# A change to a kernel

A Trainium2 kernel in raw Bass for eight cores. Each change is traced through the code before it is run; then its result is given, and at the end why.

## The inputs

From the reference program:

~~~python
D_MODEL = 1024
BATCH = 2
SEQ = 8192
DEPTH = 1
PLE_DIM = 256
D_MIX = D_MODEL
RET_HEADS = 4
RET_HEAD_DIM = 128
RET_WIDTH = RET_HEADS * RET_HEAD_DIM
RET_CHUNK = 128
MLA_HEADS = 8
MLA_NOPE_DIM = 64
MLA_ROPE_DIM = 32
MLA_QK_DIM = MLA_NOPE_DIM + MLA_ROPE_DIM
MLA_V_DIM = 64
MLA_Q_LORA = 384
MLA_KV_LORA = 256
Q_BLOCK = 128
IN_COLS = 4 * RET_WIDTH + MLA_Q_LORA + MLA_KV_LORA + MLA_ROPE_DIM
D_FF = ((8 * D_MODEL // 3 + 255) // 256) * 256
ROPE_BASE = 10000.0
EPS = 1e-6
def setup_inputs(seed: int = 0) -> dict:
    key = jax.random.key(seed)
    ks = jax.random.split(key, 24)
    L = DEPTH
    def nrm(k, shape, fan_in):
        return jax.random.normal(k, shape, jnp.float32) * (fan_in ** -0.5)
    def gain(k, shape):
        return 1.0 + 0.05 * jax.random.normal(k, shape, jnp.float32)
    return {
        "x": jax.random.normal(ks[0], (BATCH, SEQ, D_MODEL), jnp.float32),
        "p": jax.random.normal(ks[1], (DEPTH, BATCH, SEQ, PLE_DIM), jnp.float32),
        "positions": jnp.broadcast_to(jnp.arange(SEQ, dtype=jnp.int32)[None], (BATCH, SEQ)),
        "pre_mix_norm": gain(ks[2], (L, D_MODEL)),
        "w_in": nrm(ks[3], (L, D_MODEL, IN_COLS), D_MODEL),
        "ret_gn_w": gain(ks[4], (L, RET_WIDTH)),
        "mla_q_norm": gain(ks[5], (L, MLA_Q_LORA)),
        "w_uq": nrm(ks[6], (L, MLA_Q_LORA, MLA_HEADS * MLA_QK_DIM), MLA_Q_LORA),
        "mla_kv_norm": gain(ks[7], (L, MLA_KV_LORA)),
        "w_ukv": nrm(ks[8], (L, MLA_KV_LORA, MLA_HEADS * (MLA_NOPE_DIM + MLA_V_DIM)), MLA_KV_LORA),
        "w_o": nrm(ks[9], (L, D_MIX, D_MODEL), D_MIX),
        "post_mix_norm": gain(ks[10], (L, D_MODEL)),
        "pre_ffn_norm": gain(ks[11], (L, D_MODEL)),
        "w_gate": nrm(ks[12], (L, D_MODEL, D_FF), D_MODEL),
        "w_up": nrm(ks[13], (L, D_MODEL, D_FF), D_MODEL),
        "w_down": nrm(ks[14], (L, D_FF, D_MODEL), D_FF),
        "post_ffn_norm": gain(ks[15], (L, D_MODEL)),
        "w_ple_proj": nrm(ks[16], (L, PLE_DIM, D_MODEL), PLE_DIM),
        "ple_norm": gain(ks[17], (L, D_MODEL)),
        "w_ple_gate": nrm(ks[18], (L, D_MODEL, D_MODEL), D_MODEL),
        "b_ple_gate": 0.02 * jax.random.normal(ks[19], (L, D_MODEL), jnp.float32),
    }
~~~

## The kernel

This version passes the check below. Parts that the changes do not touch are left out, as marked.

~~~python
import contextlib
import math
import numpy as np
import concourse.bass as bass
import concourse.mybir as mybir
from concourse.bass_utils import run_bass_kernel_spmd
F32 = mybir.dt.float32
BF16 = mybir.dt.bfloat16
I32 = mybir.dt.int32
AF = mybir.ActivationFunctionType
ALU = mybir.AluOpType
D = 1024
S = 8192
NBLK = 64
NG = 8
NCH = 16
NOWN = 16
INC = 2720
DFF = 2816
NFC = 22
EPS = 1e-6
PI = math.pi
RET_LOGG = [math.log(1.0 - 2.0 ** (-5.0 - h)) for h in range(4)]
SM_SCALE = 1.0 / math.sqrt(96.0)
ACOLS = 53184
class Arena:
    def __init__(self, tile, ncols):
        self.t = tile
        self.n = ncols
        self.top = 0
    def f32(self, cols):
        off = self.top
        self.top += cols
        assert self.top <= self.n, ("arena overflow", self.top, self.n)
        return self.t[:, off:off + cols]
    def bf(self, cols):
        return self.f32((cols + 1) // 2).bitcast(BF16)[:, 0:cols]
    def i32(self, cols):
        return self.f32(cols).bitcast(I32)
class Chain:
    def __init__(self, e, sem, start=0):
        self.e = e
        self.sem = sem
        self.n = start
    def mark(self, ins):
        ins.then_inc(self.sem, 1)
        self.n += 1
    def settle(self):
        self.e.wait_ge(self.sem, self.n)
def build_program():
    nc = bass.Bass("TRN2", target_bir_lowering=False)
    def din(name, shape, dt=F32):
        return nc.dram_tensor(name, shape, dt, kind="ExternalInput").ap()
    x_all = din("x_all", [S, D])
    x_turned = din("x_turned", [NCH, 128, 8, 512])
    p_own = din("p_own", [NOWN * 128, 256])
    pos_all = din("pos_all", [128, NBLK], I32)
    chunk_end = din("chunk_end", [128, 8])
    before = din("before", [128, 8])
    amask = din("amask", [128, 8 * 128])
    rope_inv = din("rope_inv", [128, 80])
    pre_mix_norm = din("pre_mix_norm", [128, 8])
    w_in = din("w_in", [D, INC])
    ret_gn_w = din("ret_gn_w", [512])
    mla_q_norm = din("mla_q_norm", [384])
    w_uq = din("w_uq", [384, 768])
# ... lines 67 to 79 left out
    out = nc.dram_tensor("out", [NOWN * 128, D], F32, kind="ExternalOutput").ap()
    hs = nc.dram_tensor("hs", [NOWN * 128, D], F32, kind="Internal").ap()
    hnd = nc.dram_tensor("hnd", [NOWN * 128, D], BF16, kind="Internal").ap()
    end = nc.dram_tensor("end", [NOWN * 128, D], F32, kind="Internal").ap()
    es = contextlib.ExitStack()
    def sem(name):
        return es.enter_context(nc.semaphore(name))
    A = Arena(es.enter_context(nc.sbuf_tensor("arena", [128, ACOLS], F32))[:, :], ACOLS)
    PS = es.enter_context(nc.psum_tensor("ps", [128, 4096], F32))[:, :]
    banks = [PS[:, i * 512:(i + 1) * 512] for i in range(8)]
# ... lines 90 to 111 left out
    KT_A = A.bf(S)
# ... lines 113 to 121 left out
    XT = [A.bf(4096).rearrange("p (k t) -> p k t", k=8) for _ in range(2)]
    XS = [A.f32(1024) for _ in range(2)]
# ... lines 124 to 128 left out
    KB = [A.bf(512) for _ in range(4)]
    VE0 = [A.bf(512) for _ in range(2)]
    VE = [None] + [A.bf(512) for _ in range(3)]
    VM = [A.bf(512) for _ in range(2)]
    qb = A.bf(512)
    qkT = A.bf(1024)
    PT = A.bf(512)
    yn = A.f32(512)
    SGT = [A.f32(512) for _ in range(2)]
    ro = A.bf(512)
    CS = [A.f32(640) for _ in range(2)]
    TA, TB = QT1[:, 0:320], QT2[:, 0:320]
    TC_, TD = A.f32(320), A.f32(320)
    TI = TC_.bitcast(I32)
# ... lines 143 to 179 left out
    NB = NBLK
# ... lines 181 to 197 left out
    w_ukv3 = w_ukv_sb.rearrange("p (k n) -> p k n", k=2)
    wkv4 = w_ukv_sb.rearrange("p (k t n) -> p k t n", k=2, t=2)
    w_uq_sb = A.t[:, m_attw + 1024:m_attw + 2560].bitcast(BF16)
    wq4 = w_uq_sb.rearrange("p (k h d) -> p k h d", k=3, h=8)
    cs = A.t[:, m_attw + 2560:m_attw + 4608]
    m_am = m_attw + 4608 + 3 * 2624 + 4096 + 2048
    am = A.t[:, m_am:m_am + 512].bitcast(BF16)
    pad = A.t[:, m_ph12:m_ph12 + 2048].rearrange("p (b c) -> p b c", b=NOWN)
    def ve_of(n):
        return VE0[(n // 4) % 2] if n % 4 == 0 else VE[n % 4]
    def sp_stage1(e):
        e.dma_start(out=inv80, in_=rope_inv).then_inc(d_misc, 16)
        e.dma_start(out=pmn, in_=pre_mix_norm).then_inc(d_misc, 16)
# ... lines 211 to 213 left out
        for k in range(8):
            if k >= NST0:
                j = k - NST0
                e.wait_ge(a_w if j % 2 == 0 else v_w, j // 2 + 1)
            e.dma_start(out=stg0[k % NST0], in_=w_in_src[:, k, :]).then_inc(d_w0[k % NST0], 16)
            if k in (2, 5):
                for n in (0, 1) if k == 2 else (2, 3):
                    if n >= 2:
                        e.wait_ge(a_sx, n - 1)
                    e.dma_start(out=XS[n % 2], in_=x_all[n * 128:(n + 1) * 128, :]).then_inc(d_x[n % 2], 16)
        e.dma_start(out=kvn, in_=mla_kv_norm.rearrange("(k p) -> p k", p=128), allow_slow_non_contiguous=True).then_inc(d_an, 16)
        e.dma_start(out=qn, in_=mla_q_norm.rearrange("(k p) -> p k", p=128), allow_slow_non_contiguous=True).then_inc(d_an, 16)
        e.dma_start(out=gnw, in_=ret_gn_w.rearrange("(k p) -> p k", p=128), allow_slow_non_contiguous=True).then_inc(d_pf, 16)
        e.dma_start(out=pfn, in_=pre_ffn_norm.rearrange("(k p) -> p k", p=128), allow_slow_non_contiguous=True).then_inc(d_pf, 16)
        for n in range(4, NB):
            e.wait_ge(a_sx, n - 1)
            e.dma_start(out=XS[n % 2], in_=x_all[n * 128:(n + 1) * 128, :]).then_inc(d_x[n % 2], 16)
    def pe_stage1(e):
        e.wait_ge(g_const, 1)
        def proj(n, c0, ncols, bank):
            xt = XT[(n // 4) % 2]
            t = slice((n % 4) * 128, (n % 4 + 1) * 128)
            for kc in range(8):
                ins = e.matmul(bank[:, 0:ncols], lhsT=xt[:, kc, t], rhs=w_in3[:, kc, c0:c0 + ncols], start=(kc == 0), stop=(kc == 7))
            return ins
# ... lines 239 to 284 left out
        def update(n):
            c, s = n // 4, n % 4
            e.wait_ge(g_kb, n + 1)
            e.wait_ge(v_ve, n + 1)
            if s == 0 and c >= 1:
                e.wait_ge(v_R, c)
            for h in range(4):
                hs_ = slice(h * 128, (h + 1) * 128)
                ins = e.matmul(banks[4][:, hs_], lhsT=KB[s][:, hs_], rhs=ve_of(n)[:, hs_], start=(s == 0 and h == 0), stop=(s == 3 and h == 3))
            if s >= 1:
                e.wait_ge(a_vm, 3 * c + s)
                for h in range(4):
                    hs_ = slice(h * 128, (h + 1) * 128)
                    ins = e.matmul(banks[5][:, hs_], lhsT=KB[s][:, hs_], rhs=VM[s % 2][:, hs_], start=(s == 1 and h == 0), stop=(s == 3 and h == 3))
            ins.then_inc(p_u, 1)
# ... lines 300 to 313 left out
        def retained(c):
            e.wait_ge(a_tk, c + 1)
            e.wait_ge(v_pt, c + 1)
            e.wait_ge(v_R, c + 1)
            for h in range(4):
                hs_ = slice(h * 128, (h + 1) * 128)
                e.matmul(banks[7][:, hs_], lhsT=PT[:, hs_], rhs=VE0[c % 2][:, hs_], start=True, stop=False)
                ins = e.matmul(banks[7][:, hs_], lhsT=qkT[:, hs_], rhs=Rsel[:, hs_], start=False, stop=True)
            ins.then_inc(p_y, 1)
        def turn_qk(c):
            t6 = banks[6].bitcast(BF16)
            if c >= 1:
                e.wait_ge(a_tc, c)
            e.wait_ge(g_qb, c + 1)
            e.wait_ge(g_kb, 4 * c + 1)
            for h in range(4):
                e.transpose(out=t6[:, h * 128:(h + 1) * 128], in_=qb[:, h * 128:(h + 1) * 128], identity=ident)
            for h in range(4):
                ins = e.transpose(out=t6[:, 512 + h * 128:512 + (h + 1) * 128], in_=KB[0][:, h * 128:(h + 1) * 128], identity=ident)
            ins.then_inc(p_tq, 1)
        def inner(c):
            e.wait_ge(v_ck, 4 * c + 2)
            e.wait_ge(a_qk, c + 1)
            for h in range(4):
                hs_ = slice(h * 128, (h + 1) * 128)
                ins = e.matmul(banks[0][:, hs_], lhsT=qkT[:, 512 + h * 128:512 + (h + 1) * 128], rhs=qkT[:, hs_], start=True, stop=True)
            ins.then_inc(p_s, 1)
        def turn_cq(c):
            t6 = banks[6].bitcast(BF16)
            e.wait_ge(a_qk, c + 1)
            e.wait_ge(v_cqn, c + 1)
            for k in range(3):
                ins = e.transpose(out=t6[:, k * 128:(k + 1) * 128], in_=cqn[:, k * 128:(k + 1) * 128], identity=ident)
            ins.then_inc(p_tcq, 1)
        def turn_out(c):
            t6 = banks[6].bitcast(BF16)
            e.wait_ge(a_cq, min(c + 2, NCH))
            e.wait_ge(g_ro, c + 1)
            for h in range(4):
                ins = e.transpose(out=t6[:, h * 128:(h + 1) * 128], in_=ro[:, h * 128:(h + 1) * 128], identity=ident)
            ins.then_inc(p_tro, 1)
        e.wait_ge(d_xT[0], 16)
        for kc in range(8):
            e.wait_ge(a_w if kc % 2 == 0 else v_w, kc // 2 + 1)
            for b, (c0, ncols) in enumerate(((512, 512), (1024, 512), (2432, 288), (0, 512))):
                ins = e.matmul(banks[b][:, 0:ncols], lhsT=XT[0][:, kc, 0:128], rhs=w_in3[:, kc, c0:c0 + ncols], start=(kc == 0), stop=(kc == 7))
# ... lines 360 to 401 left out
        def squares(n):
            e.wait_ge(d_x[n % 2], 16 * (n // 2 + 1))
            e.activation(out=XS[n % 2], in_=XS[n % 2], func=AF.Square, accum_out=xss[:, n:n + 1]).then_inc(a_sx, 1)
        def tables(c):
            t = CS[c % 2]
            e.wait_ge(g_trig, c + 1)
            if c >= 2:
                e.wait_ge(v_rk, 4 * c - 4)
                e.wait_ge(v_rq, c - 1)
                e.wait_ge(g_kr, c - 1)
            e.activation(out=t[:, 0:320], in_=TD, func=AF.Sin, scale=-2 * PI)
            e.activation(out=t[:, 320:640], in_=TC_, func=AF.Sin, scale=-2 * PI).then_inc(a_trig, 1)
        def deviation(c):
            e.wait_ge(v_st, c + 1)
            e.activation(out=xsd[:, 4 * c:4 * c + 4], in_=xv[:, 4 * c:4 * c + 4], func=AF.Sqrt).then_inc(a_sd, 1)
# ... lines 417 to 487 left out
    def dve_stage1(e):
# ... lines 489 to 512 left out
        def row_scale(c):
            q = slice(4 * c, 4 * c + 4)
            e.wait_ge(a_sd, c + 1)
            e.reciprocal(out=xr[:, q], in_=xsd[:, q]).then_inc(v_xr, 1)
        def rope_products(src, t, s, T1, T2):
            s4 = src.rearrange("p (h a d) -> p h a d", h=4, a=2)
            b4 = T2.rearrange("p (h a d) -> p h a d", h=4, a=2)
            C = t[:, s * 80:s * 80 + 64]
            Sn = t[:, 320 + s * 80:320 + s * 80 + 64]
            e.tensor_tensor(out=T1.rearrange("p (h d) -> p h d", h=8), in0=src.rearrange("p (h d) -> p h d", h=8),
                            in1=C.unsqueeze(1).to_broadcast([128, 8, 64]), op=ALU.mult)
            e.scalar_tensor_tensor(out=b4[:, :, 0, :], in0=s4[:, :, 1, :], scalar=-1.0, in1=Sn.unsqueeze(1).to_broadcast([128, 4, 64]), op0=ALU.mult, op1=ALU.mult)
            return e.tensor_tensor(out=b4[:, :, 1, :], in0=s4[:, :, 0, :], in1=Sn.unsqueeze(1).to_broadcast([128, 4, 64]), op=ALU.mult)
        def group_stats(c):
            e.wait_ge(p_y, c + 1)
            if c >= 1:
                e.wait_ge(v_yn, c)
            cv.settle()
            for h in range(4):
                cv.mark(e.bn_stats(out=gnst[:, h * 6:(h + 1) * 6], in_=banks[7][:, h * 128:(h + 1) * 128]))
            cv.settle()
            for h in range(4):
                cv.mark(e.bn_aggr(out=gnst[:, 24 + 2 * h:26 + 2 * h], in_=gnst[:, h * 6:(h + 1) * 6]))
            cv.settle()
            e.tensor_tensor(out=gnst[:, 32:36], in0=gnst[:, 24:32].rearrange("p (h t) -> p h t", h=4)[:, :, 1], in1=geps[c % 2], op=ALU.add).then_inc(v_gn, 1)
        def group_norm(c):
            e.wait_ge(a_gn, c + 1)
            cv.mark(e.reciprocal(out=gnst[:, 40:44], in_=gnst[:, 36:40]))
            if c >= 1:
                e.wait_ge(g_ro, c)
            cv.settle()
            for h in range(4):
                ins = e.tensor_scalar(out=yn[:, h * 128:(h + 1) * 128], in0=banks[7][:, h * 128:(h + 1) * 128],
                                      scalar1=gnst[:, 24 + 2 * h:25 + 2 * h], scalar2=gnst[:, 40 + h:41 + h], op0=ALU.subtract, op1=ALU.mult)
            ins.then_inc(v_yn, 1)
        def carry_on(c):
            e.wait_ge(p_u, 4 * c + 4)
            e.wait_ge(g_T, c + 1)
            if c >= 1:
                e.wait_ge(p_y, c)
            e.tensor_tensor(out=Rsel, in0=Tt, in1=banks[5], op=ALU.add)
            e.tensor_tensor(out=Rst, in0=Tt, in1=banks[4], op=ALU.add).then_inc(v_R, 1)
# ... lines 555 to 559 left out
        for n in range(NB):
# ... lines 561 to 601 left out
            if s == 2:
# ... lines 603 to 609 left out
                e.tensor_tensor(out=PT.rearrange("p (h c) -> p h c", h=4), in0=banks[0].rearrange("p (h c) -> p h c", h=4),
                                in1=cmask.unsqueeze(1).to_broadcast([128, 4, 128]), op=ALU.mult).then_inc(v_pt, 1)
            if s == 3 and c + 1 < NCH:
                row_scale(c + 1)
# ... lines 614 to 622 left out
        for kc in range(2):
            e.tensor_scalar(out=w_ukv3[:, kc, :], in0=w_ukv3[:, kc, :], scalar1=kvn[:, kc:kc + 1], scalar2=None, op0=ALU.mult)
        for kc in range(3):
            cv.mark(e.tensor_scalar(out=wq4[:, kc, :, 0:96], in0=wq4[:, kc, :, 0:96], scalar1=qn[:, kc:kc + 1], scalar2=None, op0=ALU.mult))
        cv.settle()
        for kc in range(3):
            e.tensor_copy(out=wq4[:, kc, :, 96:112], in_=wq4[:, kc, :, 80:96])
            e.tensor_copy(out=wq4[:, kc, :, 112:128], in_=wq4[:, kc, :, 64:80])
    def pool_stage1(e):
# ... lines 632 to 669 left out
        def rope_key(c):
# ... lines 671 to 674 left out
            C = t[:, 0:320].rearrange("p (s d) -> p s d", s=4)[:, :, 64:80]
# ... lines 676 to 690 left out
            e.tensor_tensor(out=k5[:, :, :, 1, :], in0=a4[:, :, 1, :].unsqueeze(2).to_broadcast([128, 4, 2, 16]),
                            in1=b4[:, :, 1, :].unsqueeze(2).to_broadcast([128, 4, 2, 16]), op=ALU.add).then_inc(g_kr, 1)
        def gated(c):
            e.wait_ge(v_yn, c + 1)
            e.wait_ge(a_sg, c + 1)
            if c >= 1:
                e.wait_ge(p_tro, c)
            e.tensor_tensor(out=ro, in0=yn, in1=SGT[c % 2], op=ALU.mult).then_inc(g_ro, 1)
# ... lines 699 to 742 left out
        e.wait_ge(a_sd, NCH)
        e.dma_start(out=am, in_=amask).then_inc(d_am, 16)
        gated(NCH - 1)
    with nc.Block() as stage1:
# ... lines 747 to 751 left out
    A.top = m_ph12
# ... lines 753 to 763 left out
    VS = [v.rearrange("p (b d) -> p b d", b=NBLK) for v in (V_0, V_1, V_2)]
    KT_B = A.bf(S)
    QT = A.bf(2 * 2048)
    QT3 = QT.rearrange("p (a t) -> p a t", a=2)
    assert A.top == m_am
    A.f32(512)
    am3 = am.rearrange("p (i q) -> p i q", i=8)
    PTS = [A.bf(1024) for _ in range(4)]
    OS = A.bf(NOWN * 128).rearrange("p (b d) -> p b d", b=NOWN)
    rden = A.f32(4)
    KTS = [KT_A, KT_B, w_o_sb]
    E4 = m_E
    assert m_E6 - m_E >= 7 * 1408
    wg3 = A.t[:, m_carry:m_carry + 11264].bitcast(BF16).rearrange("p (k n) -> p k n", k=8)
    wu3 = A.t[:, E4:E4 + 11264].bitcast(BF16).rearrange("p (k n) -> p k n", k=8)
    w_o_src = w_o.rearrange("(k p) n -> p k n", p=128)
    wg_src = w_gate.rearrange("(k p) n -> p k n", p=128)
    wu_src = w_up.rearrange("(k p) n -> p k n", p=128)
    d_wo, d_wg, d_wu, g_wo = sem("d_wo"), sem("d_wg"), sem("d_wu"), sem("g_wo")
    d_kr, g_ones, a_it, v_mk = [sem("d_kr%d" % i) for i in range(2)], sem("g_ones"), sem("a_it"), sem("v_mk")
    p_it, v_it, p_sc, a_exp, p_pv, v_on = sem("p_it"), sem("v_it"), sem("p_sc"), sem("a_exp"), sem("p_pv"), sem("v_on")
    steps = []
    for h in range(8):
        for g in range(NG):
            for kc in range(2 * g + 2):
                steps.append((h, g, kc))
    NT = len(steps)
    PER = NT // 8
    def first_step(h, g):
        return PER * h + g * (g + 1)
    def width(t):
        h, g, kc = steps[t]
        return 128 if kc == 2 * g + 1 else 256
    def diagonal(t):
        h, g, kc = steps[t]
        return kc >= 2 * g
    def needed_at(it):
        kind, h, i = it
        if kind == "q":
            return first_step(h, 2 * i) - 3
        t = first_step(2 * h, i // 2) + i
        return t - 3 if kind == "k" else t + 1
    order = []
    for hp in range(4):
        start = 0 if hp == 0 else PER * (2 * hp - 1)
        for c in range(16):
            if c % 4 == 0:
                order.append((needed_at(("q", 2 * hp, c // 4)), start, ("q", 2 * hp, c // 4)))
            order += [(needed_at((kind, hp, c)), start, (kind, hp, c)) for kind in "kv"]
        order += [(needed_at(("q", 2 * hp + 1, c)), PER * 2 * hp, ("q", 2 * hp + 1, c)) for c in range(4)]
        for g in range(NG):
            t = first_step(2 * hp + 1, g + 1) + 2
            order.append((t + 24, t, ("o", hp, g)))
    order.sort(key=lambda o: (o[0], o[1]))
    items = [("q", 0, 0), ("k", 0, 0), ("v", 0, 0), ("k", 0, 1), ("v", 0, 1)]
    PRO = len(items)
    waiting = [o for o in order if o[2] not in items]
    items_at = [[] for _ in range(NT + 4)]
    since = 9
    for t in range(NT + 4):
        since += 1
        for _ in range(2):
            able = [o for o in waiting if o[1] <= t]
            if not able:
                break
            need, start, it = able[0]
            busy = t < NT and (diagonal(t) or (t + 1 < NT and diagonal(t + 1)))
            pace = 2 if it[0] == "o" or need < t + 14 or it[1] in (3, 6, 7) else 3
            if need <= t + 2 or t >= NT or (since >= pace and not busy):
                waiting.remove(able[0])
                items_at[t].append(len(items))
                items.append(it)
                since = 0
            else:
                break
    assert not waiting
    NIT = len(items)
    by_act = [w for w in range(PRO) if items[w][0] == "v"]
    count = [w + 1 - len([x for x in by_act if x <= w]) for w in range(NIT)]
    place = {it: count[w] for w, it in enumerate(items)}
    MADE = max(w for it, w in place.items() if it[0] != "o")
    KV_MADE = max(w for w, it in enumerate(items) if it[0] in "kv") + 1
    def bank_of(w):
        return banks[w] if w < PRO else banks[7]
    def last(t):
        h, g, kc = steps[t]
        return kc == 2 * g + 1
    def sp_stage2(e):
        for i in range(2):
            e.dma_start(out=KTS[i + 1][64:128, :], in_=KT_A[64:128, :]).then_inc(d_kr[i], 16)
    def pool_stage2(e):
        for v in VS:
            ins = e.memset(v[:, :, 64:65], 1.0)
        ins.then_inc(g_ones, 1)
        e.wait_ge(p_pv, 6 * PER)
        for k in range(0, 8, 4):
            e.dma_start(out=w_o3[:, k:k + 4, :], in_=w_o_src[:, k:k + 4, :]).then_inc(d_wo, 16)
# ... lines 861 to 867 left out
        ins.then_inc(g_wo, 1)
        e.wait_ge(v_it, MADE)
        for k in range(5, 8):
            e.dma_start(out=wg3[:, k, :], in_=wg_src[:, k, :]).then_inc(d_wg, 16)
        for k in range(4):
            e.dma_start(out=wu3[:, k, :], in_=wu_src[:, k, :]).then_inc(d_wu, 16)
        e.wait_ge(p_pv, 7 * PER)
        for k in range(4, 7):
            e.dma_start(out=wu3[:, k, :], in_=wu_src[:, k, :]).then_inc(d_wu, 16)
    def pe_stage2(e):
        seen = [0]
        def made(w):
            if w > seen[0]:
                e.wait_ge(v_it, w)
                seen[0] = w
        def item(w):
            kind, h, i = items[w]
            if w > PRO:
                made(count[w - 1])
            if kind == "o":
                e.wait_ge(v_on, 8 * (2 * h + 1) + i + 1)
            ps = bank_of(w)
            if kind == "k":
                for kc in range(2):
                    ins = e.matmul(ps, lhsT=wkv4[:, kc, 0, 128 * h:128 * h + 128], rhs=ck3[:, kc, i * 512:(i + 1) * 512], start=(kc == 0), stop=(kc == 1))
            elif kind == "v":
                for j in range(4):
                    t = slice((4 * i + j) * 128, (4 * i + j + 1) * 128)
                    for kc in range(2):
                        ins = e.matmul(ps[:, j * 128:(j + 1) * 128], lhsT=ck3[:, kc, t], rhs=wkv4[:, kc, 1, 128 * h:128 * h + 128], start=(kc == 0), stop=(kc == 1))
            elif kind == "o":
                for b in range(2):
                    ins = e.transpose(out=ps.bitcast(BF16)[:, b * 128:(b + 1) * 128], in_=OS[:, 2 * i + b, :], identity=ident)
            else:
                for kc in range(3):
                    ins = e.matmul(ps, lhsT=wq4[:, kc, h, :], rhs=cq3[:, kc, i * 512:(i + 1) * 512], start=(kc == 0), stop=(kc == 2))
            ins.then_inc(p_it, 1)
        def scores(t):
            h, g, kc = steps[t]
            made(place[("q", h, g // 2)])
            made(place[("k", h // 2, kc)])
            if t in (PER, 2 * PER):
                e.wait_ge(d_kr[h - 1], 16)
            if t >= 3:
                e.wait_ge(a_exp, t - 2)
            ps = pairs[t % 3]
            n = width(t)
            q = slice((g + 1) * 256 - n, (g + 1) * 256)
            for j in range(4):
                blk = 4 * kc + j
                ins = e.matmul(ps[:, j * n:(j + 1) * n], lhsT=KTS[h % 3][:, blk * 128:(blk + 1) * 128], rhs=QT3[:, h % 2, q], start=True, stop=True)
            ins.then_inc(p_sc, 1)
        def values(t):
            h, g, kc = steps[t]
            r = 8 * h + g
            if kc == 0 and r >= 1:
                e.wait_ge(v_on, r)
            if ("v", h // 2, kc) not in [items[w] for w in by_act]:
                made(place[("v", h // 2, kc)])
            if t + 4 >= NT:
                e.wait_ge(a_exp, t + 1)
            if diagonal(t):
                e.wait_ge(v_mk, 2 * r + kc - 2 * g + 1)
            n = width(t)
            for j in range(4):
                for b in range(2 - n // 128, 2):
                    ins = e.matmul(banks[6][:, b * 128:b * 128 + 65], lhsT=PTS[t % 4][:, j * n + b * 128 + n - 256:j * n + b * 128 + n - 128],
                                   rhs=VS[h % 3][:, 4 * kc + j, 0:65], start=(kc == 0 and j == 0 and b == 0), stop=(last(t) and j == 3))
            ins.then_inc(p_pv, 1)
        for w in range(PRO):
            item(w)
        e.wait_ge(g_ones, 1)
        scores(0)
        e.wait_ge(a_it, len(by_act))
        scores(1)
        scores(2)
# ... lines 944 to 950 left out
    def act_stage2(e):
        for w in by_act:
# ... lines 953 to 955 left out
            e.copy(out=VS[0][:, 4 * i:4 * i + 4, 0:64], in_=p4[:, :, 0, :])
            e.copy(out=VS[1][:, 4 * i:4 * i + 4, 0:64], in_=p4[:, :, 1, :]).then_inc(a_it, 1)
        e.activation(out=junk[:, 0:1], in_=epsc, func=AF.Exp)
        for t in range(NT):
            if t >= 4:
                e.wait_ge(p_pv, t - 3)
            e.wait_ge(p_sc, t + 1)
            n = 4 * width(t)
            e.activation(out=PTS[t % 4][:, 0:n], in_=pairs[t % 3][:, 0:n], func=AF.Exp).then_inc(a_exp, 1)
    def dve_stage2(e):
        cv.e = e
        def item(w):
            kind, h, i = items[w]
            e.wait_ge(p_it, w + 1)
            ps = bank_of(w)
            c = slice(i * 512, (i + 1) * 512)
            if kind == "k":
                e.tensor_copy(out=KTS[(2 * h) % 3][0:64, c], in_=ps[0:64, :])
                e.tensor_copy(out=KTS[(2 * h + 1) % 3][0:64, c], in_=ps[64:128, :]).then_inc(v_it, 1)
            elif kind == "v":
                p4 = ps.rearrange("p (j a d) -> p j a d", j=4, a=2)
                e.tensor_copy(out=VS[(2 * h) % 3][:, 4 * i:4 * i + 4, 0:64], in_=p4[:, :, 0, :])
                e.tensor_copy(out=VS[(2 * h + 1) % 3][:, 4 * i:4 * i + 4, 0:64], in_=p4[:, :, 1, :]).then_inc(v_it, 1)
            elif kind == "o":
                e.tensor_copy(out=mla3[:, h, i * 256:(i + 1) * 256], in_=ps.bitcast(BF16)[:, 0:256]).then_inc(v_it, 1)
            else:
                e.tensor_tensor(out=QT3[:, h % 2, c], in0=ps, in1=cs[:, c], op=ALU.mult).then_inc(v_it, 1)
        def mask(t):
            h, g, kc = steps[t]
            e.wait_ge(a_exp, t + 1)
            n = width(t)
            p3 = PTS[t % 4][:, 0:4 * n].rearrange("p (j q) -> p j q", j=4)[:, :, 0:128]
            e.tensor_tensor(out=p3, in0=p3, in1=am3[:, 4 * (kc - 2 * g):4 * (kc - 2 * g) + 4, :], op=ALU.mult).then_inc(v_mk, 1)
        def normalise(t):
            h, g, kc = steps[t]
            r = 8 * h + g
            a = h % 2
            e.wait_ge(p_pv, t + 1)
            acc3 = banks[6][:, 0:256].rearrange("p (b d) -> p b d", b=2)
            rd = rden[:, 2 * (r % 2):2 * (r % 2) + 2]
            cv.mark(e.reciprocal(out=rd.unsqueeze(2), in_=acc3[:, :, 64:65]))
            cv.settle()
            e.tensor_tensor(out=OS[:, 2 * g:2 * g + 2, 64 * a:64 * a + 64], in0=acc3[:, :, 0:64], in1=rd.unsqueeze(2).to_broadcast([128, 2, 64]),
                            op=ALU.mult).then_inc(v_on, 1)
        for w in range(PRO):
            if w not in by_act:
                item(w)
        for t in range(NT + 4):
            if t < NT and diagonal(t):
                mask(t)
            if 1 <= t <= NT and last(t - 1):
                normalise(t - 1)
            for w in items_at[t]:
                item(w)
    with nc.Block() as stage2:
        stage2.sync(sp_stage2)
        stage2.tensor(pe_stage2)
        stage2.scalar(act_stage2)
        stage2.vector(dve_stage2)
        stage2.gpsimd(pool_stage2)
    def at_f32(off, cols):
        assert off + cols <= ACOLS, ("arena overflow", off + cols)
        return A.t[:, off:off + cols]
    def at_bf(off, cols):
        return at_f32(off, (cols + 1) // 2).bitcast(BF16)[:, 0:cols]
    KA = m_carry + 11264
    RT = KA + 4096
    XW = E4 + 11264
    wd3 = at_bf(RT, NFC * 1024).rearrange("p (k n) -> p k n", k=NFC)
    bc_post = at_f32(KA, 1024)
    NHX = 5
    HX = [at_f32(KA + 1024 + i * 1024, 1024) for i in range(3)] + [at_f32(XW + 7680, 1024), at_f32(XW + 2048, 1024)]
    HN = [at_bf(XW + 3584 + i * 512, 1024) for i in range(2)]
    TM = [at_f32(XW + 4608 + i * 1024, 1024) for i in range(2)]
    HT = [at_bf(XW + 6656 + i * 512, 1024) for i in range(2)]
# ... lines 1031 to 1034 left out
    p_mx, a_rm, v_mx, g_h, a_rh, v_rh, a_hn, p_hT, v_hT = (sem("p_mx"), sem("a_rm"), sem("v_mx"), sem("g_h"), sem("a_rh"),
                                                     sem("v_rh"), sem("a_hn"), sem("p_hT"), sem("v_hT"))
    def own(ib):
        return slice(ib * 128, (ib + 1) * 128)
    def st_m(i):
        return stat[:, (i % 4) * 4:(i % 4) * 4 + 4]
    def st_h(i):
        return stat[:, 16 + (i % 4) * 4:20 + (i % 4) * 4]
    def hs_stored(e, upto_):
        for t in range(NHX):
            if len(range(t, upto_, NHX)):
                e.wait_ge(d_hs[t], 16 * len(range(t, upto_, NHX)))
    def sp_mix(e):
        e.dma_start(out=bc_post, in_=post_mix_norm.partition_broadcast(128)).then_inc(d_m3, 16)
        def rows(i):
            if i >= NHX:
                e.wait_ge(d_hs[i % NHX], 16 * (i // NHX))
                e.wait_ge(a_hn, i - NHX + 1)
            e.dma_start(out=HX[i % NHX], in_=x_all[i * 512:i * 512 + 128, :]).then_inc(d_x3[i % NHX], 16)
        def turned(i):
            e.wait_ge(v_hT, i + 1)
            e.dma_start(out=hnd[own(i), :], in_=HT[i % 2]).then_inc(d_hn[i % 2], 16)
        for i in range(3):
            rows(i)
        for i in range(NOWN):
            e.wait_ge(g_h, i + 1)
            e.dma_start(out=hs[own(i), :], in_=HX[i % NHX]).then_inc(d_hs[i % NHX], 16)
            if i + 3 < NOWN:
                rows(i + 3)
# ... lines 1064 to 1074 left out
        def turn(i):
            e.wait_ge(a_hn, i + 1)
            if i >= 2:
                e.wait_ge(v_hT, i - 1)
            tb = banks[4 + i % 2].bitcast(BF16)
            for kc in range(8):
                ins = e.transpose(out=tb[:, kc * 128:(kc + 1) * 128], in_=HN[i % 2][:, kc * 128:(kc + 1) * 128], identity=ident)
            ins.then_inc(p_hT, 1)
# ... lines 1083 to 1096 left out
        def stat_h(j):
            e.wait_ge(g_h, j + 1)
            ca.settle()
            ca.mark(e.activation(out=junk, in_=HX[j % NHX], func=AF.Square, accum_out=st_h(j)[:, 0:1]))
            ca.settle()
            e.activation(out=st_h(j)[:, 2:3], in_=st_h(j)[:, 0:1], func=AF.Sqrt, bias=epsc, scale=1.0 / 1024).then_inc(a_rh, 1)
        def norm_h(j):
            e.wait_ge(v_rh, j + 1)
            if j >= 2:
                e.wait_ge(p_hT, j - 1)
            e.activation(out=HN[j % 2], in_=HX[j % NHX], func=AF.Copy, scale=st_h(j)[:, 3:4]).then_inc(a_hn, 1)
# ... lines 1108 to 1122 left out
    def dve_mix(e):
# ... lines 1124 to 1126 left out
        def root_h(j):
            e.wait_ge(a_rh, j + 1)
            e.reciprocal(out=st_h(j)[:, 3:4], in_=st_h(j)[:, 2:3]).then_inc(v_rh, 1)
        def turned(j):
            e.wait_ge(p_hT, j + 1)
            if j >= 2:
                e.wait_ge(d_hn[j % 2], 16 * (j // 2))
            e.tensor_tensor(out=HT[j % 2].rearrange("p (k t) -> p k t", k=8), in0=banks[4 + j % 2].bitcast(BF16).rearrange("p (k t) -> p k t", k=8),
                            in1=pfn.unsqueeze(2).to_broadcast([128, 8, 128]), op=ALU.mult).then_inc(v_hT, 1)
        for i in range(NOWN):
            e.wait_ge(a_rm, i + 1)
# ... lines 1138 to 1151 left out
    def pool_mix(e):
        for k in range(7, 8):
            e.dma_start(out=wu3[:, k, :], in_=wu_src[:, k, :]).then_inc(d_wu, 16)
        for i in range(NOWN):
            e.wait_ge(d_x3[i % NHX], 16 * (i // NHX + 1))
            e.wait_ge(v_mx, i + 1)
            e.tensor_tensor(out=HX[i % NHX], in0=HX[i % NHX], in1=TM[i % 2], op=ALU.add).then_inc(g_h, 1)
    bc_pf = at_f32(KA, 1024)
    HR = [at_f32(KA + 1024, 1024), at_f32(KA + 2048, 1024)]
# ... lines 1161 to 1164 left out
    SGM = [at_f32(XW + 7680, 512), at_f32(XW + 8192, 512)]
# ... lines 1166 to 1171 left out
    NEAR = 5
# ... lines 1173 to 1176 left out
    GG = [at_f32(XW + 7680, 1024), bc_pf]
    HB = [at_bf(XW + i * 512, 1024) for i in range(2)]
# ... lines 1179 to 1190 left out
    def st_d(n):
        return stat[:, 32 + (n % 4) * 4:36 + (n % 4) * 4]
    def st_e(n):
        return stat[:, 48 + (n % 4) * 4:52 + (n % 4) * 4]
# ... lines 1195 to 1199 left out
        def rows(n):
            if n >= 14:
                e.wait_ge(g_h2, n - 1)
            elif n >= 2:
                e.wait_ge(d_h2[n % 2], 16 * (n // 2))
            e.dma_start(out=HR[n % 2], in_=hs[own(n), :]).then_inc(d_hr[n % 2], 16)
        def last_rows(n, sem_):
            e.dma_start(out=H2B[n], in_=hs[own(n), :]).then_inc(sem_, 16)
            e.dma_start(out=EN[n], in_=end[own(n), :]).then_inc(sem_, 16)
# ... lines 1209 to 1286 left out
        def turn(i):
            e.wait_ge(a_hb, i + 1)
            if i < 2:
                e.wait_ge(v_dn, NOWN - 1)
            else:
                e.wait_ge(v_h2T, i - 1)
            tb = banks[4 + i % 2].bitcast(BF16)
            for kc in range(8):
                ins = e.transpose(out=tb[:, kc * 128:(kc + 1) * 128], in_=HB[i % 2][:, kc * 128:(kc + 1) * 128], identity=ident)
            ins.then_inc(p_h2T, 1)
# ... lines 1297 to 1314 left out
    def act_stage4(e):
# ... lines 1316 to 1336 left out
        def narrow(i):
            if i < NEAR:
                e.wait_ge(d_near[i // 3], 96 if i < 3 else 64)
            elif i < 12:
                e.wait_ge(d_far[i - NEAR], 32)
            else:
                e.wait_ge(g_h2, i + 1)
            if i >= 2:
                e.wait_ge(p_h2T, i - 1)
            e.copy(out=HB[i % 2], in_=H2B[i]).then_inc(a_hb, 1)
# ... lines 1347 to 1357 left out
    def dve_stage4(e):
# ... lines 1359 to 1362 left out
        for q in range(4):
# ... lines 1364 to 1378 left out
            for b in range(4):
# ... lines 1380 to 1390 left out
                cv.settle()
                e.scalar_tensor_tensor(out=enb if n < 12 else EN[n], in0=pairs[b % 2], scalar=st_e(n)[:, 3:4], in1=bc_ple, op0=ALU.mult, op1=ALU.mult).then_inc(v_en, 1)
        def turned(i):
            e.wait_ge(p_h2T, i + 1)
            if i >= 2:
                e.wait_ge(p_gt, i - 1)
            e.tensor_copy(out=H2T[i % 2].rearrange("p k t -> p (k t)"), in_=banks[4 + i % 2].bitcast(BF16)).then_inc(v_h2T, 1)
        turned(0)
        turned(1)
        for i in range(NOWN):
            e.wait_ge(a_sg2, i + 1)
            if i < NEAR:
                e.wait_ge(d_near[i // 3], 96 if i < 3 else 64)
            elif i < 12:
                e.wait_ge(d_far[i - NEAR], 32)
# ... lines 1406 to 1410 left out
    def pool_stage4(e):
# ... lines 1412 to 1418 left out
        for q in range(4):
# ... lines 1420 to 1426 left out
            for n in range(4 * q, 4 * q + 4):
                e.wait_ge(d_hr[n % 2], 16 * (n // 2 + 1))
                e.wait_ge(v_dn, n + 1)
                e.tensor_tensor(out=HR[n % 2] if n < 12 else H2B[n], in0=HR[n % 2], in1=tmp4, op=ALU.add).then_inc(g_h2, 1)
        for i in range(NOWN):
            e.wait_ge(v_g, i + 1)
# ... lines 1433 to 1441 left out
_NC_CACHE = {}
def _rope_inv():
    inv_r = (1.0 / (np.float32(10000.0) ** (np.arange(64, dtype=np.float32) / np.float32(64)))).astype(np.float32)
    inv_m = (1.0 / (np.float32(10000.0) ** (np.arange(16, dtype=np.float32) / np.float32(16)))).astype(np.float32)
    return np.ascontiguousarray(np.broadcast_to(np.concatenate([inv_r, inv_m])[None, :], (128, 80))).astype(np.float32)
def _own_blocks(j):
    blks = []
    for g in range(NG):
        blks.append(8 * g + j)
        blks.append(8 * g + 7 - j)
    return blks
def _key_blocks(j):
    order = []
    for t, own in enumerate(_own_blocks(j)):
        order += [own] + [b for b in range(4 * t, 4 * t + 4) if b != own]
    return order
def core_rows(c):
    return c // 4, _own_blocks(c % 4)
def kernel(**inputs):
    x = np.ascontiguousarray(np.asarray(inputs["x"], dtype=np.float32))
    p = np.ascontiguousarray(np.asarray(inputs["p"], dtype=np.float32))[0]
# ... lines 1463 to 1465 left out
    W = {n: np.ascontiguousarray(np.asarray(inputs[n], dtype=np.float32)[0]) for n in wnames}
# ... lines 1467 to 1472 left out
    for c in range(8):
# ... lines 1474 to 1476 left out
        rows = np.concatenate([np.arange(k * 128, (k + 1) * 128) for k in blks])
        keys = _key_blocks(j)
# ... lines 1479 to 1487 left out
        for a in range(2):
            for s in range(4):
                che[:, a, s] = 511 - 128 * (keys[4 * a + s] % 4) - np.arange(128)
                bef[:, a, s] = float(keys[4 * a + s] < keys[4 * a])
        m["chunk_end"] = che.reshape(128, 8)
        m["before"] = bef.reshape(128, 8)
        am = np.zeros((128, 8, 128), np.float32)
        tri = (np.arange(128)[:, None] <= np.arange(128)[None, :]).astype(np.float32)
        for i in range(8):
            own = keys[4 * (i // 4)]
            if keys[i] < own:
                am[:, i, :] = 1.0
            elif keys[i] == own:
                am[:, i, :] = tri
        m["amask"] = am.reshape(128, 8 * 128)
        m["rope_inv"] = _rope_inv()
        m.update(W)
        in_maps.append(m)
    res = run_bass_kernel_spmd(nc, in_maps, core_ids=list(range(8)))
    out = np.empty((2, S, D), np.float32)
    for c in range(8):
        b, blks = owns[c]
        o = res.results[c]["out"]
        for k, blk in enumerate(blks):
# ... lines 1512 to 1514 left out
~~~

## The check

Each version is built for the chip and then run in the instruction-level simulator with its race detector on. The run must end, and the outputs must be finite and agree with the reference within bounds. A version can fail by a data race, a semaphore race, a deadlock, NaN or inf, wrong values, a read of memory that it has not written, or a refusal by the build. The simulator fills memory that was never written with NaN and refuses most reads of bytes that still belong to an earlier tile.

## Change 1, to the kernel above

~~~diff
--- before.py
+++ after.py
@@ -57,7 +57,7 @@
     pos_all = din("pos_all", [128, NBLK], I32)
     chunk_end = din("chunk_end", [128, 8])
     before = din("before", [128, 8])
-    amask = din("amask", [128, 8 * 128])
+    amask = din("amask", [128, 7 * 128])
     rope_inv = din("rope_inv", [128, 80])
     pre_mix_norm = din("pre_mix_norm", [128, 8])
     w_in = din("w_in", [D, INC])
@@ -201,7 +201,7 @@
     wq4 = w_uq_sb.rearrange("p (k h d) -> p k h d", k=3, h=8)
     cs = A.t[:, m_attw + 2560:m_attw + 4608]
     m_am = m_attw + 4608 + 3 * 2624 + 4096 + 2048
-    am = A.t[:, m_am:m_am + 512].bitcast(BF16)
+    am = A.t[:, m_am:m_am + 448].bitcast(BF16)
     pad = A.t[:, m_ph12:m_ph12 + 2048].rearrange("p (b c) -> p b c", b=NOWN)
     def ve_of(n):
         return VE0[(n // 4) % 2] if n % 4 == 0 else VE[n % 4]
@@ -767,10 +767,13 @@
     QT3 = QT.rearrange("p (a t) -> p a t", a=2)
     assert A.top == m_am
     A.f32(512)
-    am3 = am.rearrange("p (i q) -> p i q", i=8)
+    tri = am[:, 0:128]
+    pick4 = am[:, 128:896].rearrange("p (a i q) -> p a i q", a=2, i=3)
     PTS = [A.bf(1024) for _ in range(4)]
     OS = A.bf(NOWN * 128).rearrange("p (b d) -> p b d", b=NOWN)
     rden = A.f32(4)
+    QM = [A.bf(768).rearrange("p (a i q) -> p a i q", a=2, i=3) for _ in range(2)]
+    VP = [A.bf(6 * 66).rearrange("p (a i d) -> p a i d", a=2, i=3) for _ in range(3)]
     KTS = [KT_A, KT_B, w_o_sb]
     E4 = m_E
     assert m_E6 - m_E >= 7 * 1408
@@ -782,27 +785,32 @@
     d_wo, d_wg, d_wu, g_wo = sem("d_wo"), sem("d_wg"), sem("d_wu"), sem("g_wo")
     d_kr, g_ones, a_it, v_mk = [sem("d_kr%d" % i) for i in range(2)], sem("g_ones"), sem("a_it"), sem("v_mk")
     p_it, v_it, p_sc, a_exp, p_pv, v_on = sem("p_it"), sem("v_it"), sem("p_sc"), sem("a_exp"), sem("p_pv"), sem("v_on")
+    v_pk = sem("v_pk")
     steps = []
     for h in range(8):
         for g in range(NG):
-            for kc in range(2 * g + 2):
-                steps.append((h, g, kc))
+            full = [(h, g, "full", kc) for kc in range(2 * g)]
+            both, own = (h, g, "both", 2 * g), (h, g, "own", 2 * g + 1)
+            steps += full + [own, both] if h == 0 else [both, own] + full
     NT = len(steps)
     PER = NT // 8
     def first_step(h, g):
         return PER * h + g * (g + 1)
+    both_step = [t for t in range(NT) if steps[t][2] == "both"]
+    masked = [t for t in range(NT) if steps[t][2] != "full"]
+    LEAD = 6
+    pick_turn = [max(t - (4 if steps[t][0] == 0 else LEAD), -1) for t in both_step]
     def width(t):
-        h, g, kc = steps[t]
-        return 128 if kc == 2 * g + 1 else 256
-    def diagonal(t):
-        h, g, kc = steps[t]
-        return kc >= 2 * g
+        return {"full": 1024, "both": 1024, "own": 128}[steps[t][2]]
     def needed_at(it):
         kind, h, i = it
         if kind == "q":
-            return first_step(h, 2 * i) - 3
-        t = first_step(2 * h, i // 2) + i
-        return t - 3 if kind == "k" else t + 1
+            return min([t - 4 for t in range(NT) if steps[t][0] == h and steps[t][1] in (2 * i, 2 * i + 1)]
+                       + [pick_turn[8 * h + g] for g in (2 * i, 2 * i + 1)])
+        use = [t for t in range(NT) if steps[t][0] == 2 * h and (steps[t][3] == i or (steps[t][2] == "both" and i == steps[t][3] + 1))]
+        if kind == "k":
+            return min(use) - 4
+        return min([t for t in use] + [pick_turn[8 * 2 * h + i // 2]])
     order = []
     for hp in range(4):
         start = 0 if hp == 0 else PER * (2 * hp - 1)
@@ -815,6 +823,9 @@
             t = first_step(2 * hp + 1, g + 1) + 2
             order.append((t + 24, t, ("o", hp, g)))
     order.sort(key=lambda o: (o[0], o[1]))
+    due = {}
+    for need, start, it in reversed(order):
+        due[it] = max(start, min(need, min(due.values()) - 1 if due else NT + 3))
     items = [("q", 0, 0), ("k", 0, 0), ("v", 0, 0), ("k", 0, 1), ("v", 0, 1)]
     PRO = len(items)
     waiting = [o for o in order if o[2] not in items]
@@ -822,14 +833,15 @@
     since = 9
     for t in range(NT + 4):
         since += 1
-        for _ in range(2):
+        while True:
             able = [o for o in waiting if o[1] <= t]
             if not able:
                 break
             need, start, it = able[0]
-            busy = t < NT and (diagonal(t) or (t + 1 < NT and diagonal(t + 1)))
+            busy = t < NT and (t in masked or t + 1 in masked)
             pace = 2 if it[0] == "o" or need < t + 14 or it[1] in (3, 6, 7) else 3
-            if need <= t + 2 or t >= NT or (since >= pace and not busy):
+            if due[it] <= t or t >= NT or (since >= pace and not busy):
+                assert t <= need
                 waiting.remove(able[0])
                 items_at[t].append(len(items))
                 items.append(it)
@@ -845,9 +857,10 @@
     KV_MADE = max(w for w, it in enumerate(items) if it[0] in "kv") + 1
     def bank_of(w):
         return banks[w] if w < PRO else banks[7]
-    def last(t):
-        h, g, kc = steps[t]
-        return kc == 2 * g + 1
+    def group_start(t):
+        return t == 0 or steps[t - 1][0:2] != steps[t][0:2]
+    def group_end(t):
+        return t + 1 == NT or steps[t + 1][0:2] != steps[t][0:2]
     def sp_stage2(e):
         for i in range(2):
             e.dma_start(out=KTS[i + 1][64:128, :], in_=KT_A[64:128, :]).then_inc(d_kr[i], 16)
@@ -903,36 +916,57 @@
                     ins = e.matmul(ps, lhsT=wq4[:, kc, h, :], rhs=cq3[:, kc, i * 512:(i + 1) * 512], start=(kc == 0), stop=(kc == 2))
             ins.then_inc(p_it, 1)
         def scores(t):
-            h, g, kc = steps[t]
+            h, g, kind, kc = steps[t]
             made(place[("q", h, g // 2)])
-            made(place[("k", h // 2, kc)])
+            made(place[("k", h // 2, kc + 1 if kind == "both" else kc)])
             if t in (PER, 2 * PER):
                 e.wait_ge(d_kr[h - 1], 16)
+            if kind == "both":
+                e.wait_ge(v_pk, 8 * h + g + 1)
             if t >= 3:
                 e.wait_ge(a_exp, t - 2)
             ps = pairs[t % 3]
-            n = width(t)
-            q = slice((g + 1) * 256 - n, (g + 1) * 256)
-            for j in range(4):
-                blk = 4 * kc + j
-                ins = e.matmul(ps[:, j * n:(j + 1) * n], lhsT=KTS[h % 3][:, blk * 128:(blk + 1) * 128], rhs=QT3[:, h % 2, q], start=True, stop=True)
+            even, odd, rows = QT3[:, h % 2, g * 256:g * 256 + 128], QT3[:, h % 2, g * 256 + 128:g * 256 + 256], QT3[:, h % 2, g * 256:g * 256 + 256]
+            def key(blk):
+                return KTS[h % 3][:, blk * 128:(blk + 1) * 128]
+            if kind == "full":
+                for j in range(4):
+                    ins = e.matmul(ps[:, j * 256:(j + 1) * 256], lhsT=key(4 * kc + j), rhs=rows, start=True, stop=True)
+            elif kind == "own":
+                ins = e.matmul(ps[:, 0:128], lhsT=key(4 * kc), rhs=odd, start=True, stop=True)
+            else:
+                e.matmul(ps[:, 0:256], lhsT=key(4 * kc), rhs=rows, start=True, stop=True)
+                for j in range(1, 4):
+                    e.matmul(ps[:, (j + 1) * 128:(j + 2) * 128], lhsT=key(4 * kc + j), rhs=odd, start=True, stop=True)
+                qm = QM[(8 * h + g) % 2]
+                for j in range(1, 4):
+                    e.matmul(ps[:, (j + 4) * 128:(j + 5) * 128], lhsT=key(4 * kc + j), rhs=qm[:, 0, j - 1, :], start=True, stop=False)
+                    ins = e.matmul(ps[:, (j + 4) * 128:(j + 5) * 128], lhsT=key(4 * kc + 4 + j), rhs=qm[:, 1, j - 1, :], start=False, stop=True)
             ins.then_inc(p_sc, 1)
         def values(t):
-            h, g, kc = steps[t]
+            h, g, kind, kc = steps[t]
             r = 8 * h + g
-            if kc == 0 and r >= 1:
+            if group_start(t) and r >= 1:
                 e.wait_ge(v_on, r)
-            if ("v", h // 2, kc) not in [items[w] for w in by_act]:
-                made(place[("v", h // 2, kc)])
+            for c in (kc, kc + 1) if kind == "both" else (kc,):
+                if ("v", h // 2, c) not in [items[w] for w in by_act]:
+                    made(place[("v", h // 2, c)])
             if t + 4 >= NT:
                 e.wait_ge(a_exp, t + 1)
-            if diagonal(t):
-                e.wait_ge(v_mk, 2 * r + kc - 2 * g + 1)
-            n = width(t)
-            for j in range(4):
-                for b in range(2 - n // 128, 2):
-                    ins = e.matmul(banks[6][:, b * 128:b * 128 + 65], lhsT=PTS[t % 4][:, j * n + b * 128 + n - 256:j * n + b * 128 + n - 128],
-                                   rhs=VS[h % 3][:, 4 * kc + j, 0:65], start=(kc == 0 and j == 0 and b == 0), stop=(last(t) and j == 3))
+            if kind != "full":
+                e.wait_ge(v_mk, masked.index(t) + 1)
+            v, vp = VS[h % 3], VP[r % 3]
+            if kind == "full":
+                work = [(2 * j + b, v[:, 4 * kc + j, 0:65], b) for j in range(4) for b in range(2)]
+            elif kind == "own":
+                work = [(0, v[:, 4 * kc, 0:65], 1)]
+            else:
+                work = [(0, v[:, 4 * kc, 0:65], 0), (1, v[:, 4 * kc, 0:65], 1)]
+                work += [(j + 1, v[:, 4 * kc + j, 0:65], 1) for j in range(1, 4)]
+                work += [(j + 5, vp[:, b, j, 0:65], b) for j in range(3) for b in range(2)]
+            for x, (col, val, b) in enumerate(work):
+                ins = e.matmul(banks[6][:, b * 128:b * 128 + 65], lhsT=PTS[t % 4][:, col * 128:(col + 1) * 128], rhs=val,
+                               start=(group_start(t) and x == 0), stop=(group_end(t) and x + 1 == len(work)))
             ins.then_inc(p_pv, 1)
         for w in range(PRO):
             item(w)
@@ -960,7 +994,7 @@
             if t >= 4:
                 e.wait_ge(p_pv, t - 3)
             e.wait_ge(p_sc, t + 1)
-            n = 4 * width(t)
+            n = width(t)
             e.activation(out=PTS[t % 4][:, 0:n], in_=pairs[t % 3][:, 0:n], func=AF.Exp).then_inc(a_exp, 1)
     def dve_stage2(e):
         cv.e = e
@@ -981,13 +1015,23 @@
             else:
                 e.tensor_tensor(out=QT3[:, h % 2, c], in0=ps, in1=cs[:, c], op=ALU.mult).then_inc(v_it, 1)
         def mask(t):
-            h, g, kc = steps[t]
             e.wait_ge(a_exp, t + 1)
-            n = width(t)
-            p3 = PTS[t % 4][:, 0:4 * n].rearrange("p (j q) -> p j q", j=4)[:, :, 0:128]
-            e.tensor_tensor(out=p3, in0=p3, in1=am3[:, 4 * (kc - 2 * g):4 * (kc - 2 * g) + 4, :], op=ALU.mult).then_inc(v_mk, 1)
+            p = PTS[t % 4][:, 0:128]
+            e.tensor_tensor(out=p, in0=p, in1=tri, op=ALU.mult).then_inc(v_mk, 1)
+        def pick(r):
+            t = both_step[r]
+            h, g, kind, kc = steps[t]
+            if r >= 2:
+                e.wait_ge(p_sc, both_step[r - 2] + 1)
+            e.wait_ge(v_it, max(place[("q", h, g // 2)], place[("v", h // 2, kc)], place[("v", h // 2, kc + 1)]))
+            if r >= 3:
+                e.wait_ge(p_pv, both_step[r - 3] + 1)
+            q4 = QT3[:, h % 2, g * 256:g * 256 + 256].rearrange("p (a q) -> p a q", a=2)
+            v4 = VS[h % 3][:, 4 * kc:4 * kc + 8, :].rearrange("p (a i) d -> p a i d", a=2)
+            e.tensor_tensor(out=QM[r % 2], in0=q4.unsqueeze(2).to_broadcast([128, 2, 3, 128]), in1=pick4, op=ALU.mult)
+            e.tensor_tensor(out=VP[r % 3][:, :, :, 0:65], in0=v4[:, :, 1:4, 0:65], in1=pick4[:, :, :, 0:65], op=ALU.mult).then_inc(v_pk, 1)
         def normalise(t):
-            h, g, kc = steps[t]
+            h, g, kind, kc = steps[t]
             r = 8 * h + g
             a = h % 2
             e.wait_ge(p_pv, t + 1)
@@ -1000,13 +1044,21 @@
         for w in range(PRO):
             if w not in by_act:
                 item(w)
+        e.wait_ge(a_it, len(by_act))
+        e.wait_ge(g_ones, 1)
+        for r in range(64):
+            if pick_turn[r] < 0:
+                pick(r)
         for t in range(NT + 4):
-            if t < NT and diagonal(t):
+            if t in masked:
                 mask(t)
-            if 1 <= t <= NT and last(t - 1):
+            if 1 <= t <= NT and group_end(t - 1):
                 normalise(t - 1)
             for w in items_at[t]:
                 item(w)
+            for r in range(64):
+                if pick_turn[r] == t:
+                    pick(r)
     with nc.Block() as stage2:
         stage2.sync(sp_stage2)
         stage2.tensor(pe_stage2)
@@ -1453,7 +1505,8 @@
 def _key_blocks(j):
     order = []
     for t, own in enumerate(_own_blocks(j)):
-        order += [own] + [b for b in range(4 * t, 4 * t + 4) if b != own]
+        front, behind = list(range(4 * t, own)), list(range(own + 1, 4 * t + 4))
+        order += [own] + (front + behind if t % 2 == 0 else behind + front)
     return order
 def core_rows(c):
     return c // 4, _own_blocks(c % 4)
@@ -1491,15 +1544,13 @@
                 bef[:, a, s] = float(keys[4 * a + s] < keys[4 * a])
         m["chunk_end"] = che.reshape(128, 8)
         m["before"] = bef.reshape(128, 8)
-        am = np.zeros((128, 8, 128), np.float32)
-        tri = (np.arange(128)[:, None] <= np.arange(128)[None, :]).astype(np.float32)
-        for i in range(8):
-            own = keys[4 * (i // 4)]
-            if keys[i] < own:
-                am[:, i, :] = 1.0
-            elif keys[i] == own:
-                am[:, i, :] = tri
-        m["amask"] = am.reshape(128, 8 * 128)
+        am = np.zeros((128, 7, 128), np.float32)
+        am[:, 0, :] = np.arange(128)[:, None] <= np.arange(128)[None, :]
+        for i in range(3):
+            am[:, 1 + i, :] = float(keys[1 + i] < keys[0])
+            am[:, 4 + i, :] = float(keys[5 + i] < keys[4])
+        assert np.array_equal(am[:, 1:4] + am[:, 4:7], np.ones((128, 3, 128), np.float32))
+        m["amask"] = am.reshape(128, 7 * 128)
         m["rope_inv"] = _rope_inv()
         m.update(W)
         in_maps.append(m)
~~~

### Trace

1. Hunks in order.
 - `amask` shrinks to 7*128 columns and `am` to 448 fp32 words.
 - `tri`/`pick4` replace `am3`; new SBUF buffers `QM` (2) and `VP` (3).
 - New semaphore `v_pk`; steps become "full", "both" and "own"; `both_step`, `masked`, `LEAD` and `pick_turn` are new.
 - `width` and `needed_at` are rewritten, and item placement follows `due`.
 - `group_start`/`group_end` replace `last`.
 - `scores` and `values` are rewritten (score pairs, bank 6), and the exp width changes.
 - `mask` is narrowed, `pick` is new, and the DVE loop calls it.
 - Host: key order and mask contents.

2. Host order: do the two picks complement each other? For even t the own block is 8g+j, with j blocks before it, and the order is own, front, behind, so slots 1..3 hold j ones and then zeros. For odd t own is 8g+7-j; `behind` has j blocks and comes first, giving j zeros and then ones. The sum is 1 for j=0..3, so the assert holds. `che` and `bef` are computed from `keys`, so they follow the new order.

3. Mask bytes. 448 fp32 words are 896 bf16; `tri` takes 0:128 and `pick4` 128:896 = 2*3*128. The DMA casts fp32 to bf16 from gpsimd, which the Trainium skill's DMA page allows on that engine only. The wait on `d_am` is in no printed line. The old mask(0) read `am` after `a_exp` 1, so its cover must precede scores(0)/exp(0) or sit earlier on DVE. The new first pick also follows `e.wait_ge(a_it, len(by_act))`, which includes ACT's prologue loop.

4. Scores of "both", columns. Key 0 writes 0:256; j=1..3 write 256:384, 384:512, 512:640; the picked groups write 640:768, 768:896, 896:1024. None crosses column 512. Each picked group is start then accumulate, back to back, before the next start clears the bank bits, so no partial sum is lost. One of the two terms is zero, leaving the chosen score. All operands are bf16 in SBUF.

5. Values. Column 0 goes to b=0, columns 1..4 to b=1, and 5..7 through `vp[:, b, j, 0:65]` to both. Column 64 of VP is the ones column times the pick, so denominators match. In bank 6 only the group's first matmul starts; later regions find their bits clear and overwrite. For h=0 "own" writes b=1 first and "both" adds b=0 and b=1, which is sound.

6. VP column 65 is never written: is it read? Every use is `0:65`, so no. VS column 64 comes from the memset behind `g_ones`, on which DVE waits before pick(0). The patterns in `pick` have three free dims on SBUF, and all inputs start at partition 0, so the quadrant hazard does not arise. QM is written by the instruction ahead of the one carrying `v_pk`; the Vector queue is strict FIFO by the skill's TensorE page.

7. Space: QM takes 768 words and VP 594, so 1362 words (5448 bytes) are added. The base offsets are left out, so the total cannot be formed.

8. Slot reuse. `pick(r)` waits `p_sc` for `both_step[r-2] + 1` before writing QM[r%2], and `p_pv` for `both_step[r-3] + 1` before VP[r%3]. Both increments sit on the last matmul of their step. VS[0] is rewritten by v(1,·) items only from turn 72, after normalise(71) has waited `p_pv` 72. These closures hold.

9. The other direction: does scores of group r know that pick(r) is done? The wait is `e.wait_ge(v_pk, 8 * h + g + 1)`, a count, right only if picks are issued in r order. NT/8 gives PER = 72. For h=0 "both" closes its group:
 - r=0: step 1, turn -1.
 - r=1: step 5, turn 1.
 - r=2: step 11, turn 7.
 - r=6: step 55, turn 51.
 - r=7: group 56..71, step 71, turn 71-4 = 67.
 For h≥1 "both" opens its group and the lead is 6:
 - r=8: step 72, turn 66.
 - r=9: step 74, turn 68.
 - r=10: step 78, turn 72.
 The order is therefore ... 6, 8, 7, 9 ...: pick(8) runs at turn 66, pick(7) at 67. This is the only inversion, since every later head uses the same lead.

10. Consequence. Seven picks, 0..6, bring `v_pk` to 7; pick(8) brings it to 8; pick(7) to 9. scores(71) has r=7 and waits `v_pk` >= 8, which pick(8) meets. It then reads QM[7%2] = QM[1], which pick(7) writes afterwards; pick(8) wrote QM[0]. Before pick(7), QM[1] holds group 5's picked queries.

11. Does another wait order pick(7) before scores(71)? `made(place[("q", 0, 3)])` and k(0,15) concern items needed by turn 66 at latest. v(0,15) has need 67, and DVE runs turn 67's items before that turn's picks. `a_exp` 69 leads to `p_sc` 69 and `p_pv` 65, with no DVE work past turn 66. The previous masked step is 55, so `v_mk` adds nothing; `v_on` 7 belongs to turn 56.

12. PE items wait `made(count[w - 1])`. To cover pick(7), a PE item issued before scores(71) must wait on an item that DVE handles at turn 68 or later. scores(71) carries the wait `a_exp` >= 69 that values(68) relies on, so it is issued around step 68. Two items at turn 68 would be needed: q(1,1) has need 72, and k(1,·)/v(1,·) start at 72, so nothing forces a second one there. The issuing loop itself is left out, but no printed wait supplies the order.

13. The same for VP[7%3] = VP[1]: values(71) waits `v_mk` for step 71, and mask(71) is issued on DVE after pick(7), so that read is ordered. scores(72) waits `v_pk` 9, which comes after both. Of these reads, only that of QM[1] by scores(71) is exposed.

14. Hang check: pick(9) at turn 68 waits `p_sc` 72, so scores(71), whose `v_pk` 8 is already given; pick(10) at 72 waits `p_sc` 73 and `p_pv` 72, needing mask(71), done a turn earlier. No cycle appears.

15. Weighing: arithmetic, PSUM flags and slot reuse stand. The fault is the count on `v_pk`: at the change from head 0 to head 1 the picks swap, and scores(71) is released by pick(8) while the write of QM[1] is unordered with its read. In simulated time pick(7) probably lands first, so values might be right, but the race detector should report DVE's write against PE's read. Forecast: a data race on QM.

Verdict before the run: it fails with a data race (chance of passing: 12 in 100).

### Result

The version failed with a data race.

~~~text
RaceCondition: Single-core race (core 0)
WRITE(arena) without proper synchronization with prior op READ(arena) which is PE instruction #4004, but this WRITE is only synchronized with PE instructions through #3999.
Prior Instruction I-8910 :  PE Matmult out=[dt.float32@ps_set+2688:[[4096, 128], [1, 128]]] in=[dt.bfloat16@arena_set+104236:[[106368, 128], [1, 128]], dt.bfloat16@arena_set+33572:[[106368, 128], [1, 128]]] start_tensor_calc=True stop_tensor_calc=False tile_size=(128, 128) tile_position=(0, 0) 
Current Instruction I-18419 : DVE TensorTensor out=[dt.bfloat16@arena_set+104236:[[106368, 128], [1, 768]]] in=[dt.bfloat16@arena_set+93988:[[106368, 128], [128, 2], [0, 3], [1, 128]], dt.bfloat16@arena_set+96420:[[106368, 128], [1, 768]]] op=AluOpType.mult 
~~~

## Trying a fix

Steps 9 to 11 found it. I-18419 is pick(7): 93988 is group 7's queries, 104236 is QM[1]. PE #4004 (I-8910) is scores(71)'s first picked matmul; DVE is ordered only through #3999. A repair must issue picks in r order.

~~~diff
--- before.py
+++ after.py
@@ -801,4 +801,5 @@
     LEAD = 6
     pick_turn = [max(t - (4 if steps[t][0] == 0 else LEAD), -1) for t in both_step]
+    pick_turn = [min(pick_turn[r:]) for r in range(len(pick_turn))]
     def width(t):
         return {"full": 1024, "both": 1024, "own": 128}[steps[t][2]]
~~~

Only pick_turn[7] changes, 67 to 66. Within turn 66 the loop runs pick(7) before pick(8), so `v_pk` >= 8 covers QM[1] before scores(71). `needed_at` now asks for v(0,14) and v(0,15) by 66; the due turns still fit their needs, but the items change order. The left-out PE loop could expose a deadlock or a second race. A pass is likely. Chance of passing: 84 in 100.

The patched version passed the check.

The run passed, so issuing pick(7) before pick(8) in turn 66 cures the fault in the simulator; the patched version was not run on a chip. No wait was added. In exchange pick(7) runs one turn earlier, v(0,14) and v(0,15) are needed one turn earlier, and items in that window change order. The sentence "A repair must issue picks in r order" is too strict: the wait in `scores` could instead count the pick's place in the order of issue, so that scores(71) would wait for `v_pk` >= 9. That form was not run. The turns of all other picks stay as they were, so no second place needs mending.

## Why change 1 failed

A wait on `v_pk` counts picks, while scores need a particular one. The count names group r only if picks are issued in order of r. Before the change, the masks ran on DVE in step order, and `v_mk` was counted in that same order. The hazard is real on a chip too: the Trainium skill's overview says that engines run in parallel and synchronize only through semaphores.

The trace in hindsight. The trace's forecast of a data race on QM was right. Steps 9 and 10 decided it, and both hold.

Two steps hold a false sentence. Step 11: "The previous masked step is 55" passes over step 70, an "own" step that is masked as well. Its `v_mk` wait sits in values(70), which likely is issued after scores(71), so the conclusion stands. Step 15: "In simulated time pick(7) probably lands first, so values might be right". The message gives the PE read as prior and the DVE write as current, so scores(71) read QM[1] before pick(7) wrote it.

Step 12 rested partly on the left-out issuing loop of `pe_stage2`, and step 3 on an unprinted wait for `d_am`. The failing run settles step 12's doubt: no other wait ordered the pair. The patched version's pass supports the mask, PSUM and slot-reuse closures in the simulator.

To carry over. When a counted semaphore stands for "item r is done", check that the producer issues items in the order that the count assumes, or wait for the item's place in the order of issue, as `place` does for `v_it`. Look especially where a lead or offset differs between ranges of r, as at the change from head 0 to head 1 here.
